# A change to a kernel

A Trainium2 kernel in Tile. Each change is traced through the code before it is run; then its result is given, and at the end why.

## The inputs

From the reference program:

~~~python
D_MODEL = 1024
BATCH = 1
SEQ = 512
DEPTH = 1
N_META = 16
GRID_W = 64
Q_BLOCK = 128
HEAD_DIM = 64
ROPE_THETA = 10000.0
EPS = 1e-6
A_HEADS = 8
A_KV_HEADS = 2
A_GROUP = A_HEADS // A_KV_HEADS
A_WIDTH = A_HEADS * HEAD_DIM
A_KV_WIDTH = A_KV_HEADS * HEAD_DIM
B_HEADS = 4
B_VDIM = 2 * HEAD_DIM
B_WIDTH = B_HEADS * B_VDIM
MIX_WIDTH = A_WIDTH + B_WIDTH
IN_WIDTH = A_WIDTH + 2 * A_KV_WIDTH + 3 * B_WIDTH
D_FF = -(-8 * D_MODEL // (3 * 256)) * 256
MLA_HEADS = 8
MLA_Q_RANK = 384
MLA_KV_RANK = 256
MLA_NOPE_DIM = 64
MLA_ROPE_DIM = 32
MLA_V_DIM = 64
MLA_QK_DIM = MLA_NOPE_DIM + MLA_ROPE_DIM
FOX_HEADS = 8
FOX_HEAD_DIM = 64
FOX_WIDTH = FOX_HEADS * FOX_HEAD_DIM
MIX_WIDTH_2 = MLA_HEADS * MLA_V_DIM + FOX_WIDTH
BLOCK_Q = 128
IN_SPLITS = (MLA_Q_RANK, MLA_KV_RANK, MLA_ROPE_DIM, FOX_WIDTH, FOX_WIDTH, FOX_WIDTH, FOX_HEADS)
IN_WIDTH_2 = sum(IN_SPLITS)
PEER_HEADS = 8
N_KEYS = 128
N_EXPERTS = N_KEYS * N_KEYS
PEER_QDIM = 256
PEER_HALF = PEER_QDIM // 2
def setup_inputs(seed=0):
    out = dict(first_inputs(seed))
    for name, value in second_inputs(seed + 1).items():
        if name != "x":
            out[name + "_2"] = value
    return out
def setup_inputs(seed=0):
    import zlib
    import numpy as np
    out = dict(_drawn_inputs(seed))
    spreads = {}
    factors = {'a_q_norm_g': 8.0,
     'a_k_norm_g': 8.0,
     'b_lambda_k1': 8.0,
     'b_lambda_q2': 8.0,
     'b_ada_2': 7.54,
     'norm1_g_2': 8.0,
     'mla_qa_g_2': 8.0,
     'mla_kva_g_2': 8.0,
     'w_uq_2': 2.899,
     'mla_q_g_2': 8.0,
     'mla_k_g_2': 8.0,
     'fox_q_g_2': 8.0,
     'fox_k_g_2': 8.0,
     'norm2_g_2': 8.0}
    for name, (base, spread) in spreads.items():
        noise = np.random.default_rng([zlib.crc32(name.encode()), seed]).standard_normal(out[name].shape)
        drawn = base * np.exp(spread * noise) if base else spread * noise
        out[name] = __import__('jax').numpy.asarray(drawn.astype(out[name].dtype))
    for name, factor in factors.items():
        out[name] = (out[name] * factor).astype(out[name].dtype)
    return out
~~~

## The kernel

This version passes the check below. Parts that the changes do not touch are left out, as marked.

~~~python
import math
from contextlib import ExitStack, contextmanager
import numpy as np
import concourse.bass as bass
import concourse.tile as tile
from concourse import mybir
F32 = mybir.dt.float32
F32R = mybir.dt.float32r
BF16 = mybir.dt.bfloat16
I32 = mybir.dt.int32
U32 = mybir.dt.uint32
AF = mybir.ActivationFunctionType
OP = mybir.AluOpType
AX = mybir.AxisListType
PSUM = bass.MemoryType.PSUM
DRAM = bass.MemoryType.DRAM
P = 128
NTOK = 512
NMETA = 16
NKEY = NTOK + NMETA
HK = NKEY // 2
EPS = 1e-6
ALL = slice(0, NTOK)
HALVES = (slice(0, 256), slice(256, 512))
# ... lines 25 to 28 left out
NROW = 6
# ... lines 30 to 38 left out
_VECS = ["ga", "gf", "g1", "g2", "bada", "gqa", "gkva", "gsub", "foxq", "foxk", "mlaq", "mlak", "bf"]
_VW = {"ga": 8, "gf": 8, "g1": 8, "g2": 8, "bada": 48, "gqa": 3, "gkva": 2, "gsub": 1, "foxq": 1, "foxk": 1,
       "mlaq": 1, "mlak": 1, "bf": 1}
# ... lines 42 to 51 left out
def _arrays(i):
    f = {k: np.asarray(v) for k, v in i.items()}
    out = {}
    xm = np.concatenate([f["x"][0], f["meta_tokens"]], axis=0).T
    out["xrows"] = xm.T
    out["xt"] = xm.reshape(2, 4, P, NKEY).transpose(0, 2, 1, 3).reshape(2, P, 4 * NKEY)
    split = np.concatenate([np.arange(0, 64, 2), np.arange(1, 64, 2)])
# ... lines 59 to 62 left out
    qb, kb, vb = heads(w, 768, 8), heads(w, 1280, 8), w[:, 1792:2304]
    parts = [np.concatenate([ka, va], 1), qa]
    for u in range(2):
        s = slice(256 * u, 256 * u + 256)
        parts += [np.concatenate([kb[:, s], vb[:, s]], 1), qb[:, s]]
    out["w_in"] = _chunks(np.concatenate([_rows(p) for p in parts], 1))
    wo = f["w_out"][0]
    out["w_out"] = np.concatenate([_chunks(np.concatenate(list(_blocks(w, 8)), 1))
                                   for w in (wo[:512], wo[512:])])
    wg, wu = _blocks(f["w_gate"][0], NF), _blocks(f["w_up"][0], NF)
    out["w_gu"] = np.concatenate([wg, wu], 2)
    wd = f["w_down"][0].reshape(2, FH, P, 8, P).transpose(2, 0, 3, 1, 4).reshape(P, 2 * 8 * FH * P)
    out["w_dn"] = _chunks(wd)
    wa = f["w_ada_2"].T.reshape(24, 2, P, 1024).transpose(0, 2, 1, 3).reshape(24, P, 2048)
# ... lines 77 to 83 stand in the diff
        s = slice(256 * u, 256 * u + 256)
        parts += [fq[:, s], np.concatenate([fk[:, s], fv[:, s]], 1)]
    out["w_in2f"] = _chunks(np.concatenate([_rows(p) for p in parts], 1))
    uq = f["w_uq_2"].reshape(3, P, 4, 192)
    ukv = f["w_ukv_2"].reshape(2, P, 4, 2, 2, 64).transpose(0, 1, 2, 4, 3, 5).reshape(2, P, 4, 256)
    out["w_mla"] = np.concatenate([uq.transpose(2, 1, 0, 3).reshape(4, P, 576),
                                   ukv.transpose(2, 1, 0, 3).reshape(4, P, 512)], 2)
    out["w_o"] = np.concatenate([_chunks(np.concatenate(list(_blocks(w, 8)), 1))
                                 for w in (f["w_o_2"][512:], f["w_o_2"][:256], f["w_o_2"][256:512])])
    out["w_pq"] = _chunks(np.concatenate(list(_blocks(f["w_pq_2"], 16)), 1))
# ... lines 94 to 98 left out
    vec = {
        "ga": _cols(f["attn_norm_g"][0]), "gf": _cols(f["ffn_norm_g"][0]), "g1": _cols(f["norm1_g_2"]),
        "g2": _cols(f["norm2_g_2"]), "bada": _cols(f["b_ada_2"]), "gqa": _cols(f["mla_qa_g_2"]),
        "gkva": _cols(f["mla_kva_g_2"]), "gsub": _cols(f["b_subln_g"][0]),
# ... lines 103 to 109 stand in the diff
            f["b_k_norm_g"][0][split], f["mla_q_g_2"][64:], f["mla_k_g_2"][64:],
            f["b_lambda_q1"][0], f["b_lambda_k1"][0], f["b_lambda_q2"][0], f["b_lambda_k2"][0]]
    out["rows"] = np.concatenate(rows)[None, :]
    out["c"] = f["c_2"].reshape(1, 1024)
    out["pos"] = f["positions_2"].reshape(4, P).T
    th = np.float32(10000.0)
    inv = th ** (-np.arange(0, 32, 2, dtype=np.float32) / np.float32(32))
    t = np.arange(NTOK)
    r, c = (t // 64).astype(np.float32), (t % 64).astype(np.float32)
    a = np.concatenate([r[:, None] * inv, c[:, None] * inv], 1)
    a = np.concatenate([a, np.zeros((NMETA, 32), np.float32)], 0)
    invb = th ** (-np.arange(0, 64, 2, dtype=np.float32) / np.float32(64))
    b = np.concatenate([np.arange(NMETA, NKEY), np.arange(NMETA)]).astype(np.float32)[:, None] * invb
    pad = np.zeros((5 * P - NKEY, 32), np.float32)
    tab = []
    for x in (a, b):
        for fn in (np.cos, np.sin):
            tab.append(np.concatenate([fn(x), pad], 0).reshape(5, P, 32).transpose(1, 0, 2).reshape(P, 160))
    out["trig"] = np.concatenate(tab, 1).astype(np.float32)
    out["invf"] = inv[None, :].astype(np.float32)
    return {k: np.ascontiguousarray(v) for k, v in out.items()}
class Stream:
# ... lines 132 to 135 left out
        self.tiles, self.parts = {}, {}
        self.nraw, self.extra = 2, None
        self.left = {}
    def add(self, ap, widths, act=None, slow=0):
# ... lines 140 to 142 left out
        for w in widths:
            self.pieces.append((e, off, w, act, slow > 0 and len(self.pieces) % slow == 0))
            off += w
        self.entries.append((ap, off))
# ... lines 147 to 152 left out
        self.tiles[e] = t
        self.loaded = e + 1
        return t
    def load(self):
        while self.loaded < len(self.entries):
# ... lines 158 to 161 left out
            if self.extra is not None and e % 3 == self.third:
# ... lines 163 to 168 left out
    def pump(self, n=99):
        nc = self.nc
        self.load()
        while n > 0 and self.split < len(self.pieces):
            j = self.split
            e, off, w, act, slow = self.pieces[j]
            if sum(p[3] is None for p in self.pieces[self.freed:j]) >= self.depth or e >= self.loaded:
                break
            src = self.tiles[e][:, off:off + w]
            if act is not None:
# ... lines 179 to 197 left out
    def free(self, j):
        self.freed = max(self.freed, j)
        while self.freed < len(self.pieces) and self.pieces[self.freed][3] is not None and self.freed < self.split:
            self.freed += 1
def _merge(main, filler):
    free = 0.0
    for c in main:
        free += c
        while free > 0:
            f = next(filler, None)
            if f is None:
                break
            free -= f
def _pipeline(n, stages):
    for i in range(n + max(l for _, l in stages)):
# ... lines 213 to 222 left out
class Program:
    def __init__(self, tc, d, out):
        self.tc, self.nc, self.d, self.out = tc, tc.nc, d, out
    def build(self):
        tc, nc = self.tc, self.nc
        with ExitStack() as ctx:
            ent = lambda **k: ctx.enter_context(tc.tile_pool(**k))
            self.cp = ent(name="cp", bufs=1)
            self.sm = ent(name="sm", bufs=24)
            self.rawp = ent(name="rawp", bufs=2)
            self.ringp = ent(name="ringp", bufs=5)
            self.mp = ent(name="mp", bufs=11)
            self.ptp = ent(name="ptp", bufs=8)
# ... lines 236 to 241 left out
        with self.tc.tile_pool(name="ph" + name, bufs=1) as self.ph:
# ... lines 243 to 253 left out
    def pt(self, shape, dt=F32, name="pt"):
        return self.ptp.tile(shape, dt, tag="pt", name=name)
    def tmp(self, shape, dt=F32, name="p"):
        return self.pp.tile(shape, dt, tag="p", name=name)
# ... lines 258 to 261 left out
    def bank(self, shape=(P, 512), name="b"):
        return self.psb.tile(list(shape), F32, tag="b", name=name)
    def bank2(self, name="s2"):
        return self.pss.tile([P, 2, 512], F32, tag="s2", name=name)
# ... lines 266 to 285 left out
    def mm3(self, out, a, b, start, stop):
        mm = self.nc.tensor.matmul
        mm(out=out, lhsT=a[0], rhs=b[0], start=start, stop=False)
        mm(out=out, lhsT=a[0], rhs=b[1], start=False, stop=False)
        mm(out=out, lhsT=a[1], rhs=b[0], start=False, stop=stop)
# ... lines 291 to 293 left out
    def constants(self):
        nc, cp, d = self.nc, self.cp, self.d
        self.ident = cp.tile([P, P], F32, name="ident")
        self.identb = cp.tile([P, P], BF16, name="identb")
        self.maskb = cp.tile([P, P], BF16, name="maskb")
# ... lines 299 to 310 left out
        self.vt = cp.tile([P, nv], F32, name="vecs")
# ... lines 312 to 317 left out
    def row(self, lo, n):
        a = self.d["rows"][0:1, lo:lo + n]
        return bass.AP(tensor=a.tensor, offset=a.offset, ap=[[0, P], [1, n]])
    def rstd_cols(self, acc, n, width, name, first=0):
        nc = self.nc
        ps = self.bank((P, 4, 96), name="ssb")
        for i in range(n):
            for j, a in enumerate(acc):
# ... lines 326 to 332 left out
    def diag(self, r, n):
        dg = self.tmp([P, n * P], name="dg")
        self.nc.vector.tensor_tensor(out=dg.rearrange("p (i q) -> p i q", i=n),
                                     in0=self.ident.unsqueeze(1).to_broadcast([P, n, P]),
                                     in1=r[:, 0:n].unsqueeze(2).to_broadcast([P, n, P]), op=OP.mult)
        return dg
    def program(self):
# ... lines 340 to 342 left out
        two = [1024, 1024]
        self.pc = pc = {}
        pc["in"] = [st.add(a, two, slow=SLOW[0] if i > 2 else 0) for i, a in enumerate(ch("w_in"))][0]
# ... lines 346 to 348 left out
        for i in range(2):
            s = slice(1024 * i, 1024 * i + 1024)
# ... lines 351 to 374 left out
        pc["in2a"] = [st.add(a, two, slow=SLOW[5] if i == 1 else 0) for i, a in enumerate(ch("w_in2a"))][0]
        pc["in2f"] = [st.add(a, two, slow=SLOW[2] if i > 2 else 0) for i, a in enumerate(ch("w_in2f"))][0]
        pc["mla"] = [st.add(a, [576, 512], slow=SLOW[3]) for a in ch("w_mla")]
        pc["o"] = [st.add(a, two, slow=SLOW[4]) for a in ch("w_o")][0]
        pc["pq"] = [st.add(a, two, slow=SLOW[6] if i > 1 else 0) for i, a in enumerate(ch("w_pq"))][0]
# ... lines 380 to 389 left out
        for i, g in enumerate(self.order):
# ... lines 391 to 404 left out
    def block1(self, xts):
        nc, st, d = self.nc, self.st, self.d
        ga = self.v["ga"]
        self.ah = [self.slot([P, 4, NKEY], F32R, name="ah") for _ in range(2)]
        self.al = [self.slot([P, 4, NKEY], F32R, name="al") for _ in range(2)]
# ... lines 410 to 412 left out
        nc.gpsimd.dma_start(out=lv, in_=self.row(4 * 64 + 64, 256).rearrange("p (a b) -> p a b", a=4))
        xrow = [self.pt([P, 1024], name="xrow") for _ in range(5)]
        for i in range(5):
            n = P if i < 4 else NMETA
# ... lines 417 to 426 left out
        self.rs1 = self.ph.tile([P, 5], F32, name="rs1")
        self.rs1q = self.ph.tile([P, 5], F32, name="rs1q")
        nc.vector.memset(self.rs1, 1.0)
        s1, v = self.small(5), self.small(5)
        for i in range(5):
            n = P if i < 4 else NMETA
# ... lines 433 to 437 left out
        for n, c in ((P, slice(0, 4)), (NMETA, slice(4, 5))):
# ... lines 439 to 441 left out
        nc.vector.scalar_tensor_tensor(out=self.rs1q, in0=self.rs1, scalar=1.0 / 64, in1=self.rs1,
                                       op0=OP.mult, op1=OP.mult)
        A, B = {"nh": 8, "dv": 64}, [{"nh": 4, "dv": 128} for _ in range(2)]
# ... lines 445 to 450 stand in the diff
        def filler():
            yield from self.proj1(A, 0, {4: constants})
            yield from self.proj1(B[0], 1)
# ... lines 454 to 464 left out
        for _ in self.filler:
# ... lines 466 to 471 left out
    def lam(self, lv):
# ... lines 473 to 477 left out
        nc.vector.reduce_sum(out=s, in_=pr, axis=AX.X)
# ... lines 479 to 481 left out
        self.nlam = self.ph.tile([P, 1], F32, name="nlam")
        nc.vector.scalar_tensor_tensor(out=self.nlam, in0=e[:, 1:2], scalar=-lam0, in1=e[:, 0:1],
                                       op0=OP.add, op1=OP.subtract)
        self.gsub = self.ph.tile([P, 1], F32, name="gsubs")
        nc.vector.tensor_scalar(out=self.gsub, in0=self.v["gsub"], scalar1=1.0 - lam0, scalar2=None, op0=OP.mult)
    def rotary_loads(self, kind, engine):
        d = self.d
        tr = self.pt([P, 2, 5, 32], name="trig")
        engine.dma_start(out=tr, in_=d["trig"][:, kind * 320:kind * 320 + 320].rearrange(
            "p (a t f) -> p a t f", a=2, t=5))
        gn = self.pt([P, 2, 64], name="gains")
        engine.dma_start(out=gn, in_=self.row(kind * 128, 128).rearrange("p (a b) -> p a b", a=2))
        return tr, gn
    def rotary_tables(self, tr, gn, new):
        nc = self.nc
        tab = new([P, 2, 2, 4, 64], name="tab")
        meta = self.ph.tile([NMETA, 1, 2, 1, 64], F32, tag="tabm", bufs=2, name="tabm")
        for n, t, tiles, qks in ((P, tab, slice(0, 4), range(2)), (NMETA, meta, slice(4, 5), range(1, 2))):
            m = tiles.stop - tiles.start
            for j, qk in enumerate(qks):
                for h in range(2):
                    g = gn[:n, qk, 32 * h:32 * h + 32].unsqueeze(1).to_broadcast([n, m, 32])
                    g2 = gn[:n, qk, 32 - 32 * h:64 - 32 * h].unsqueeze(1).to_broadcast([n, m, 32])
# ... lines 505 to 512 left out
        return lambda qk, cs, i: tab[:, qk, cs, i] if i < 4 else meta[:, 0, cs, 0]
    def rotate(self, out, src, tc_, ts, n, nh, half):
        nc = self.nc
        w = 2 * half
# ... lines 517 to 522 left out
        b = lambda t, lo, k: (t[:n, lo:lo + k].unsqueeze(1) if len(lead) == 2 else
                              t[:n, lo:lo + k].unsqueeze(1).unsqueeze(1)).to_broadcast(lead + [k])
# ... lines 525 to 527 left out
        nc.vector.tensor_tensor(out=cut(v(m2), 0, half), in0=cut(src, half, w), in1=b(ts, 0, half), op=OP.mult)
        nc.vector.tensor_tensor(out=cut(v(m2), half, w), in0=cut(src, 0, half), in1=b(ts, half, half), op=OP.mult)
        nc.gpsimd.tensor_tensor(out=out, in0=m1[:n], in1=m2[:n], op=OP.add)
    def products(self, ps, tok, n, first, width, per, last=False):
        st = self.st
        for k in range(8):
            hi, lo = st.get(first + k // per)
            s = slice((k % per) * width, (k % per) * width + width)
            a = (self.ah[k // 4][:, k % 4, tok:tok + n], self.al[k // 4][:, k % 4, tok:tok + n])
            self.mm3(ps[:n, :width], a, (hi[:, s], lo[:, s]), k == 0, k == 7)
            if last and (k + 1) % per == 0:
                st.free(first + k // per + 1)
                st.pump(1)
            yield self.tend(3 * max(width, 256) / 2400)
# ... lines 542 to 546 left out
    def head_rstd(self, sq, n, nh, by):
        nc = self.nc
        ss, v, u = self.small(nh), self.small(nh), self.small(nh)
        nc.vector.reduce_sum(out=ss[:n], in_=sq[:n], axis=AX.X)
        nc.vector.tensor_scalar(out=v[:n], in0=ss[:n], scalar1=by, scalar2=EPS, op0=OP.mult, op1=OP.add)
# ... lines 552 to 556 left out
    def transposed(self, blocks, n, dst, tok, scale=None, rows=P):
        nc = self.nc
        nb = len(blocks)
        ps = self.bank((P, nb, P), name="tps")
        for j, s in enumerate(blocks):
            nc.tensor.transpose(out=ps[:rows, j, :n], in_=s, identity=self.ident[:n, :n])
        self.evac(dst[0][:rows, :, tok:tok + n], dst[1][:rows, :, tok:tok + n], ps[:rows, :, :n], scale)
    def stacked(self, src, dst, tok):
        nc = self.nc
        ps = self.bank((P, 4, P), name="tps")
        for j, a in enumerate(self.pairs(src, P, 4)):
            nc.tensor.transpose(out=ps[:, j, :], in_=a, identity=self.ident)
        for r in (slice(0, 64), slice(64, P)):
            for g, d in enumerate(dst):
                nc.scalar.copy(out=d[r, r.start // 64:4:2, tok:tok + P], in_=ps[r, 2 * g:2 * g + 2])
        for r, o in ((slice(0, 64), slice(64, P)), (slice(64, P), slice(0, 64))):
            for g, d in enumerate(dst):
                k = slice(r.start // 64, 4, 2)
                nc.vector.tensor_tensor(out=d[o, k, tok:tok + P], in0=ps[r, 2 * g:2 * g + 2],
                                        in1=d[r, k, tok:tok + P].bitcast(F32), op=OP.subtract)
    def evac(self, hi, lo, ps, scale=None):
        nc = self.nc
        if scale is None:
# ... lines 580 to 585 left out
    def proj1(self, U, unit, then={}):
        nc, st = self.nc, self.st
        first = self.pc["in"] + (0, 6, 12)[unit]
        qfirst = first + (2 if unit == 0 else 4)
        nk = 2 if unit == 0 else 4
        dv = 128 if unit == 0 else 256
        kw = 64 * nk
        width = kw + dv
        per = 1024 // width
        nkb = 2
# ... lines 596 to 605 stand in the diff
        if unit == 0:
            U["q"] = tuple(self.slot([P, 4, NTOK], F32R, name="qt") for _ in range(2))
        else:
            qt = self.slot([P, 2, 2, NTOK], F32R, name="qt")
            U["q"] = (qt[:, 0], qt[:, 1])
        def keys(i, ps):
            n = P if i < 4 else NMETA
            ks = ps[:n, 0:kw].rearrange("p (h f) -> p h f", h=nk)
            ss = self.head_sq(ks, n, nk, 64)
            kr = self.tmp([P, 4, 64], name="kr")
            src = ks.unsqueeze(2).to_broadcast([n, 2, 2, 64]) if unit == 0 else ks
            self.rotate(kr[:n], src, tab(1, 0, i), tab(1, 1, i), n, 4, 32)
# ... lines 618 to 624 stand in the diff
                if unit == 0:
                    fo = f[:n].rearrange("p (a b) -> p a b", a=2)
                    nc.vector.tensor_scalar(out=fo, in0=u[:n, 0:2].unsqueeze(2).to_broadcast([n, 2, 2]),
                                            scalar1=r, scalar2=None, op0=OP.mult)
                else:
                    nc.vector.tensor_scalar(out=f[:n], in0=u[:n], scalar1=r, scalar2=None, op0=OP.mult)
                nc.vector.tensor_tensor(out=kr[:n], in0=kr[:n], in1=f[:n].unsqueeze(2).to_broadcast([n, 4, 64]),
                                        op=OP.mult)
            return scaled, lambda: self.transposed(self.pairs(kr, n, 2), n, U["k"], i * P)
        def queries(i, ps):
            qs = ps[:, :64 * nq].rearrange("p (h f) -> p h f", h=nq)
            ss = self.head_sq(qs, P, nq, 64)
            qr = self.tmp([P, nq, 64], name="qr")
            self.rotate(qr, qs, tab(0, 0, i), tab(0, 1, i), P, nq, 32)
            u = self.head_rstd(ss, P, nq, self.rs1q[:, i:i + 1])
            def scaled():
# ... lines 641 to 643 left out
                nc.vector.tensor_tensor(out=qr, in0=qr, in1=f.unsqueeze(2).to_broadcast([P, nq, 64]), op=OP.mult)
            def turned():
                if unit == 0:
# ... lines 647 to 652 left out
        for i in range(9):
            ps = self.bank(name="pj")
            if i < 5:
                yield from self.products(ps, i * P, P if i < 4 else NMETA, first, width, per, i == 4)
            else:
                yield from self.products(ps, (i - 5) * P, P, qfirst, qw, 1024 // qw, i == 8)
# ... lines 659 to 661 left out
            if unit > 0 or i > 1:
                st.pump(2)
    def follow(self, scaled, turned, lags):
        self.late.append([0.0, list(zip(lags, (scaled, turned)))])
    def tend(self, us):
        for e in self.late:
            e[0] += us
            if e[1][0][0] <= e[0]:
# ... lines 670 to 690 stand in the diff
        return nb
    def turn1(self, p, pt, pm, s2):
        nc = self.nc
        ps = self.bank((P, 4, P), name="tp")
        m = s2[0:NMETA, 0, HK:HK + P]
# ... lines 696 to 702 stand in the diff
        self.nc.tensor.transpose(out=ps, in_=os, identity=self.ident)
        hi, lo = self.mixed[k]
        self.evac(hi[:, t * P:t * P + P], lo[:, t * P:t * P + P], ps, scale)
    def attend1(self, A, B):
        nc = self.nc
        mm = nc.tensor.matmul
        todo = [(A, t, h, None) for t in range(4) for h in range(8)]
        todo += [(B[u], t, h, u) for u in range(2) for t in range(4) for h in range(2)]
        at = [{} for _ in todo]
        s2 = []
# ... lines 713 to 723 stand in the diff
            e["sum"] = at[i - 1]["sum"] if u is None and h % 2 else self.small(2)
            e["p"] = []
            for j, (s, nb) in enumerate(e.pop("s")):
                p = self.tmp([P, NKEY], name="prob")
                c = h % 2 if u is None else j
                nc.scalar.activation(out=p.rearrange("p (a b) -> p a b", a=2), in_=s, func=AF.Exp, bias=nb,
                                     accum_out=e["sum"][:, c:c + 1])
                e["p"].append(p)
        def combine(i):
            if todo[i][3] is None:
                return
            e = at[i]
# ... lines 736 to 741 left out
            e["r"], e["p"] = r, [p2]
        def turn(i, own, older):
            if (todo[i][3] is None) != own:
                return
# ... lines 746 to 752 stand in the diff
            e = at[i]
            k = h % 2
            if u is None:
                e["o"] = at[i - 1]["o"] if k else self.bank((P, 2, 64), name="o")
                o, c = e["o"][:, k], slice(64 * (h // 4), 64 * (h // 4) + 64)
            else:
                o, c = self.bank((P, P), name="o"), slice(128 * h, 128 * h + 128)
            for j in range(4):
                mm(out=o, lhsT=e["pt"][:, k, j, :], rhs=U["v"][:, j, c], start=j == 0, stop=False)
            mm(out=o, lhsT=e["pm"], rhs=U["vm"][:, c], start=False, stop=True)
            if u is None and k == 0:
                return
            e["os"] = os = self.ph.tile([P, P], F32, tag="os", bufs=4, name="os")
            if u is None:
                r = self.small(2)
                nc.vector.reciprocal(out=r, in_=e["sum"])
                nc.vector.tensor_tensor(out=os.rearrange("p (a b) -> p a b", a=2), in0=e.pop("o"),
                                        in1=r.unsqueeze(2).to_broadcast([P, 2, 64]), op=OP.mult)
            else:
                nc.scalar.activation(out=os, in_=o, func=AF.Copy, scale=e["r"][:, 0:1])
                sq, e["ss"] = self.tmp([P, P], name="osq"), self.small(1)
                nc.scalar.activation(out=sq, in_=os, func=AF.Square, accum_out=e["ss"])
        def norm(i):
            if todo[i][3] is None:
                return
            e = at[i]
            v, r = self.small(1), self.small(1)
            nc.vector.tensor_scalar(out=v, in0=e["ss"], scalar1=1.0 / 128, scalar2=EPS, op0=OP.mult, op1=OP.add)
            self.rsqrt(r, v, 1)
            e["r"] = r
        def normed(i):
            if todo[i][3] is None:
                return
            e = at[i]
            nc.vector.tensor_scalar(out=e["os"], in0=e["os"], scalar1=e["r"], scalar2=None, op0=OP.mult)
        def back(i):
            U, t, h, u = todo[i]
            if u is None:
                if h % 2:
                    if h // 2 not in self.mixed:
                        self.mix_tiles(0, 2)
                    self.turn_back(at[i].pop("os"), h // 2, t)
            else:
# ... lines 796 to 798 left out
                self.turn_back(at[i].pop("os"), k, t, self.gsub)
        yield from _pipeline(len(todo), [(lambda i: turn(i, False, -1), 2), (scores, 0), (lambda i: turn(i, True, -2), 2),
                                         (exps, 0), (combine, 1), (values, 4), (norm, 5), (normed, 6),
                                         (back, LAST1)])
    def out_part(self, first, ks, gate=None, done=None, parts=(ALL,), at={}):
        st = self.st
        per = 1024 // (len(ks) * P)
        for i, c in enumerate(parts):
            n_ = c.stop - c.start
            for dblk in range(8):
                hi, lo = st.get(first + dblk // per)
                ps = self.bank(name="po")[:, 0:n_]
                for n, k in enumerate(ks):
                    o = (dblk % per * len(ks) + n) * P
                    self.mm3(ps, (hi[:, o:o + P], lo[:, o:o + P]), [m[:, c] for m in self.mixed[k]],
                             n == 0, n == len(ks) - 1)
                    yield self.tend(3 * n_ / 2400)
# ... lines 816 to 818 left out
                if (i, dblk) in at:
                    at[i, dblk]()
                if dblk % per == per - 1 and i == len(parts) - 1:
                    st.free(first + dblk // per + 1)
                    if not at or dblk < 7:
                        st.pump(2)
    def add_x(self, k, ps, gate, c):
        nc, x = self.nc, self.x(k)[:, c]
        if gate is None:
# ... lines 828 to 848 left out
    def norm(self, g, shift, scale, name):
# ... lines 850 to 852 left out
        self.ah = [self.slot([P, 4, NTOK], F32R, name="ah") for _ in range(2)]
        self.al = [self.slot([P, 4, NTOK], F32R, name="al") for _ in range(2)]
# ... lines 855 to 859 left out
        def spread(h):
            rb[h] = self.bank(name="rb")[:, 0:256]
# ... lines 862 to 876 left out
        sums, diag, spread, block = norm
# ... lines 878 to 914 left out
    def ffn(self):
# ... lines 916 to 926 left out
        for half in range(2):
# ... lines 928 to 933 left out
            def products(ps, j, k):
                hi, lo = st.get(j)
                s = slice(k * P, k * P + P)
                self.mm3(ps, (hi[:, s], lo[:, s]), (self.ah[k // 4][:, k % 4, :], self.al[k // 4][:, k % 4, :]),
                         k == 0, k == 7)
# ... lines 939 to 1012 left out
        sums, diag, spread, block = self.norm1
# ... lines 1014 to 1025 left out
        U = [{} for _ in range(6)]
# ... lines 1027 to 1049 left out
        sums, diag, spread, block = self.norm2
# ... lines 1051 to 1055 left out
    def trig2(self):
# ... lines 1057 to 1070 left out
        kk = self.tmp([P, 4, 16], name="kk")
# ... lines 1072 to 1086 left out
        for qk in range(2):
# ... lines 1088 to 1098 left out
        self.gmla = self.ph.tile([P, 1], F32, name="gmla")
        nc.vector.memset(self.gmla, 1.0)
        nc.vector.tensor_tensor(out=self.gmla[0:64], in0=self.v["mlaq"][0:64], in1=self.v["mlak"][0:64], op=OP.mult)
    def compressed(self):
# ... lines 1103 to 1108 left out
        kf = self.pt([40, NTOK], name="kf")
# ... lines 1110 to 1144 left out
    def shared_key(self, kf):
        nc = self.nc
        ps = self.bank((P, 4, 40), name="kpt")
        for i in range(4):
            nc.tensor.transpose(out=ps[:, i, :], in_=kf[:, i * P:i * P + P], identity=self.ident[0:40, 0:40])
        self.kpr = self.ph.tile([P, 4, 32], F32, name="kpr")
        self.kss = self.ph.tile([P, 4], F32, name="kss")
# ... lines 1152 to 1156 left out
        nc.vector.reduce_sum(out=self.kss, in_=sq, axis=AX.X)
# ... lines 1158 to 1164 left out
        self.z = self.ph.tile([P, 4, 8], F32, name="fz")
        nc.scalar.copy(out=self.z, in_=kcf[:, :, 32:40])
    def forget(self):
        nc = self.nc
        e, u, l = (self.ph.tile([P, 4, 8], F32, name=n) for n in ("fe", "fu", "fln"))
        start = list(range(17, 2, -2))
        def series(ks):
            for k in ks:
# ... lines 1173 to 1194 left out
    def forget_sums(self):
        nc, l, tri = self.nc, self.logs, self.tri
        ps = self.bank(name="fc")[0:8]
# ... lines 1198 to 1207 left out
        self.frow = []
        for side in range(2):
            t = self.ph.tile([P, 2, NTOK], BF16, name=f"frow{side}")
# ... lines 1211 to 1215 left out
            self.frow.append(t)
    def proj_fox(self, U, unit):
        nc, st = self.nc, self.st
        first = self.pc["in2f"] + 6 * unit
        kt = self.slot([P, 2, 2, NTOK], F32R, name="kt")
        U["k"] = (kt[:, 0], kt[:, 1])
        U["v"] = self.pt([P, 4, 256], name="vt")
        qt = self.slot([P, 2, 2, NTOK], F32R, name="qt")
        U["q"] = (qt[:, 0], qt[:, 1])
        for i in range(8):
            ps = self.bank(name="pj")
            t = i % 4
            if i < 4:
                yield from self.products(ps, t * P, P, first, 256, 4, i == 3)
            else:
                yield from self.products(ps, t * P, P, first + 2, 512, 2, i == 7)
# ... lines 1232 to 1237 left out
            def scaled(n=n, u=u, by=0.125 if i < 4 else 1.0):
                if by != 1.0:
                    nc.vector.tensor_scalar(out=u, in0=u, scalar1=by, scalar2=None, op0=OP.mult)
                nc.vector.tensor_tensor(out=n, in0=n, in1=u.unsqueeze(2).to_broadcast([P, 4, 64]), op=OP.mult)
# ... lines 1242 to 1247 left out
    def proj_mla(self, U, unit):
        nc, st = self.nc, self.st
        first = self.pc["mla"][unit]
        qt, kt = self.slot([P, 2, 2, NTOK], F32R, name="qt"), self.slot([P, 2, 2, NTOK], F32R, name="kt")
        U["q"], U["k"] = (qt[:, 0], qt[:, 1]), (kt[:, 0], kt[:, 1])
        if unit % 2 == 0:
            self.vm = self.pt([P, 2, 4, 128], name="vt")
        U["v"] = self.vm[:, unit % 2]
        qh, ql = st.get(first)
        kh, kl = st.get(first + 1)
        for i in range(4):
            tk = slice(i * P, i * P + P)
            pj = self.bank(name="pj")
            ps, pk = pj[:, 0:192], pj[:, 192:448]
            for k in range(3):
                s = slice(192 * k, 192 * k + 192)
                self.mm3(ps, (self.cq[0][:, k, tk], self.cq[1][:, k, tk]), (qh[:, s], ql[:, s]), k == 0, k == 2)
            yield self.tend(0.97)
            for k in range(2):
                s = slice(256 * k, 256 * k + 256)
                self.mm3(pk, (self.ckv[0][:, k, tk], self.ckv[1][:, k, tk]), (kh[:, s], kl[:, s]), k == 0, k == 1)
            if i == 3:
                st.free(first + 2)
            q = ps.rearrange("p (h f) -> p h f", h=2)
# ... lines 1272 to 1278 stand in the diff
            self.rotate(qs[:, :, 64:96], q[:, :, 64:96], self.tab2[:, 0, 0, i], self.tab2[:, 0, 1, i], P, 2, 16)
            nc.scalar.activation(out=U["v"][:, i, :], in_=pk[:, 128:256], func=AF.Copy, scale=self.rkv[:, i:i + 1])
            v, u = self.small(4), self.small(4)
            nc.vector.reduce_sum(out=v[:, 0:2], in_=sq[:, 0:192].rearrange("p (h f) -> p h f", h=2), axis=AX.X)
            nc.vector.reduce_sum(out=v[:, 2:4], in_=sq[:, 192:320].rearrange("p (h f) -> p h f", h=2), axis=AX.X)
# ... lines 1284 to 1287 left out
            self.rsqrt(u, v, 4)
            def scaled(i=i, qs=qs, ks=ks, u=u):
                f = self.small(4)
                nc.vector.tensor_scalar(out=f[:, 0:2], in0=u[:, 0:2], scalar1=self.rq[:, i:i + 1], scalar2=96.0 ** -0.5,
# ... lines 1292 to 1305 stand in the diff
            yield self.tend(0.65)
    def attend2(self, units):
        nc = self.nc
        mm = nc.tensor.matmul
        todo = [(u, t, h) for u in range(6) for t in range(4) for h in range(4 if u < 2 else 2)]
# ... lines 1311 to 1335 stand in the diff
            s, nb = e.pop("s")
            n = (t + 1) * P
            e["sum"] = at[i - 1]["sum"] if k else self.small(2)
            e["p"] = self.tmp([P, n], name="prob")
            nc.scalar.activation(out=e["p"], in_=s, func=AF.Exp, bias=nb, accum_out=e["sum"][:, k:k + 1])
        def turn(i):
            u, t, h = todo[i]
            e, k = at[i], h % 2
            e["pt"] = at[i - 1]["pt"] if k else self.pt([P, 2, 4, P], name="pt")
            p = e.pop("p")
            ps = self.bank((P, 4, P), name="tp")
# ... lines 1347 to 1349 left out
        def values(i):
            u, t, h = todo[i]
            e, k = at[i], h % 2
            e["o"] = at[i - 1]["o"] if k else self.bank((P, 2, 64), name="ov")
            for j in range(t + 1):
                mm(out=e["o"][:, k], lhsT=e["pt"][:, k, j, :], rhs=units[u]["v"][:, j, 64 * h:64 * h + 64],
                   start=j == 0, stop=j == t)
            if k:
                r = self.small(2)
                nc.vector.reciprocal(out=r, in_=e["sum"])
                e["os"] = self.ph.tile([P, P], F32, tag="os", bufs=3, name="os")
                nc.vector.tensor_tensor(out=e["os"].rearrange("p (a b) -> p a b", a=2), in0=e["o"],
                                        in1=r.unsqueeze(2).to_broadcast([P, 2, 64]), op=OP.mult)
        def back(i):
            u, t, h = todo[i]
            if h % 2:
# ... lines 1366 to 1368 left out
                self.turn_back(at[i]["os"], k, t)
        yield from _pipeline(len(todo), [(turn, 3), (scores, 0), (exps, 0), (values, 5), (back, LAST2)])
    def peer(self):
# ... lines 1372 to 1380 left out
        pss = [self.bank(name="qp") for _ in range(4)]
        self.first_products(self.norm2, pss, pc["pq"], self.rest)
        self.iota = self.ph.tile([P, P], F32, name="iota")
        nc.gpsimd.iota(self.iota, pattern=[[1, P]], base=0, channel_multiplier=0, allow_small_or_imprecise_dtypes=True)
        self.iota16 = self.ph.tile([P, 16, 8], BF16, name="iota16")
# ... lines 1386 to 1392 left out
        def copied(j, ps):
            qp = self.tmp([P, NTOK], name="qp")
            nc.scalar.copy(out=qp, in_=ps)
            found.append((j, qp))
        for j in range(4):
            copied(j, pss[j])
        for j in range(4, 16):
            ps = self.bank(name="qp")
# ... lines 1401 to 1404 left out
            for _ in range(1 + (len(found) > 2 and j % 2)):
                self.halves(*found.pop(0), keys, val, idx)
            if j in (6, 7):
                hf.append(self.natural(j - 6))
# ... lines 1409 to 1411 left out
        self.rows = self.sparse()
# ... lines 1413 to 1416 left out
        for n, _ in enumerate(early):
# ... lines 1418 to 1420 left out
        self.yres = [self.bank(name="yres")[:, 0:TD] for _ in range(6)]
        self.yacc = [self.tmp([P, TD], name="yacc") for _ in range(2)]
        st.widen(lambda: self.slot([P, 2048], name="raw3"))
        nxt = None
        for i in range(64):
# ... lines 1426 to 1431 left out
            if i < 63:
# ... lines 1433 to 1436 left out
                elif nxt is None:
# ... lines 1438 to 1441 left out
            at = dict(zip((3, 5), todo[1:]))
            if i == 63:
                for _ in self.rows:
                    pass
                yt = [self.bank((P, 4, P), name="yt") for _ in range(2)]
# ... lines 1447 to 1449 left out
                for k in range(8):
                    self.finish(k, slice(0, NS), yt[k // 4][:, k % 4, 0:NS])
            if i < 62 and self.order[i + 2] < EARLY:
# ... lines 1453 to 1456 left out
                at[7] = at_end
            self.v_phase(i, w, at)
# ... lines 1459 to 1568 left out
    def dense_gates(self, t, ee, gt, first):
# ... lines 1570 to 1579 left out
        def ones(n):
            blk, q = todo[n]
# ... lines 1582 to 1597 left out
        for n, (blk, q) in enumerate(todo):
# ... lines 1599 to 1613 left out
    def best_sums(self, val, top, topc, t):
        nc = self.nc
        cand = self.slot([P, 8, 80], name="cand")
        s1, s2 = val[:, t, 0:16:2, :], val[:, t, 1:16:2, :]
# ... lines 1618 to 1644 left out
    def softmax(self, top, gt):
# ... lines 1646 to 1649 left out
        mx, sm, rs = self.small(32)[:, 0:n], self.small(32)[:, 0:n], self.small(32)[:, 0:n]
# ... lines 1651 to 1671 left out
    def sparse(self):
        nc = self.nc
        buf = [self.slot([P, 2, 1024], name="rows") for _ in range(NROW // 2)]
        row = [buf[i // 2][:, i % 2] for i in range(NROW)]
# ... lines 1676 to 1787 left out
~~~

## The check

Each version is built for the chip and then run in the instruction-level simulator with its race detector on. The run must end, and the outputs must be finite and agree with the reference within bounds. A version can fail by a data race, a semaphore race, a deadlock, NaN or inf, wrong values, a read of memory that it has not written, or a refusal by the build. The simulator fills memory that was never written with NaN and refuses most reads of bytes that still belong to an earlier tile. Tile gives a tile its slot at its first write; tiles of one tag take their slots in the order in which the code first writes them, while other ready work may be reordered; a deadlock over slots is found when the kernel is built.

## Change 1, to the kernel above

~~~diff
--- before.py
+++ after.py
@@ -77,7 +77,8 @@
     out["w_ada"] = wa
     w = f["w_in_2"]
     cq, ckv, kpe, fq, fk, fv, fl = np.split(w, np.cumsum([384, 256, 32, 512, 512, 512]), axis=1)
-    kf = np.concatenate([kpe, fl, np.zeros((1024, 88), w.dtype)], 1)
+    turn = np.array([0, 2, 1, 3, 4, 6, 5, 7])
+    kf = np.concatenate([kpe, fl[:, turn], np.zeros((1024, 88), w.dtype)], 1)
     out["w_in2a"] = _chunks(np.concatenate(list(_blocks(np.concatenate([cq, ckv, kf], 1), 6)), 1))
     parts = []
     for u in range(2):
@@ -103,7 +104,7 @@
         "foxq": np.tile(f["fox_q_g_2"], 2)[:, None], "foxk": np.tile(f["fox_k_g_2"], 2)[:, None],
         "mlaq": np.concatenate([f["mla_q_g_2"], np.zeros(32, np.float32)])[:, None],
         "mlak": np.concatenate([f["mla_k_g_2"], np.zeros(32, np.float32)])[:, None],
-        "bf": np.concatenate([np.zeros(32, np.float32), f["b_f_2"], np.zeros(88, np.float32)])[:, None],
+        "bf": np.concatenate([np.zeros(32, np.float32), f["b_f_2"][turn], np.zeros(88, np.float32)])[:, None],
     }
     out["vecs"] = np.concatenate([vec[n] for n in _VECS], 1)
     rows = [f["a_q_norm_g"][0][split], f["a_k_norm_g"][0][split], f["b_q_norm_g"][0][split],
@@ -445,6 +446,10 @@
         self.late = []
         self.mixed = {}
         self.at_step, self.spare = 0, 0.0
+        self.pms = [self.ph.tile([P, P], F32, name=f"pm{i}") for i in range(3)]
+        self.vms = [None] + [self.ph.tile([P, 256], F32, name=f"vm{i}") for i in range(2)]
+        for t in self.pms + self.vms[1:]:
+            nc.gpsimd.memset(t, 0.0)
         def constants():
             self.tab = self.rotary_tables(*loads1, self.pt)
             self.lam(lv)
@@ -596,10 +601,12 @@
         kt = self.slot([P, 2, nkb, NKEY], F32R, name="kt")
         U["k"] = (kt[:, 0], kt[:, 1])
         if unit == 0:
-            U["v"] = self.pt([P, 4, 128], name="vt")
+            U["v"] = self.pt([P, 5, 128], name="vt")
+            self.vms[0] = U["v"][:, 4, :]
+            nc.gpsimd.memset(self.vms[0], 0.0)
         else:
             U["v"] = self.pt([P, 4, 256], name="vt")
-        U["vm"] = self.ph.tile([NMETA, 256], F32, tag="vm", bufs=2, name="vm")
+        U["vm"] = self.vms[unit]
         tab = self.tab
         nq = U["nh"]
         nb = nq // 2
@@ -618,7 +625,7 @@
             u = self.head_rstd(ss, n, nk, self.rs1q[:n, i:i + 1])
             pv = ps[:n, kw:kw + dv]
             r = self.rs1[:n, i:i + 1]
-            v = U["v"][:, i, :] if i < 4 else U["vm"][:, :dv]
+            v = U["v"][:, i, :] if i < 4 else U["vm"][:n, :dv]
             nc.scalar.activation(out=v, in_=pv, func=AF.Copy, scale=r)
             def scaled():
                 f = self.small(4)
@@ -670,21 +677,23 @@
                 e[1].pop(0)[1]()
         self.late = [e for e in self.late if e[1]]
         return us
-    def scores1(self, U, hb, row, kb, t):
+    def scores1(self, U, hb, kb, t):
         s = self.bank2()
-        if row is None:
-            q = U["q"][hb // 4][:, hb % 4, t * P:t * P + P]
-            for c in range(2):
-                for k in range(2):
-                    self.nc.tensor.matmul(out=s[:, c, :HK], lhsT=q, rhs=U["k"][k][:, kb, c * HK:c * HK + HK],
-                                          start=k == 0, stop=k == 1)
-            return s
-        r = slice(row, row + 64)
-        q = tuple(a[r, hb, t * P:t * P + P] for a in U["q"])
+        q = U["q"][hb // 4][:, hb % 4, t * P:t * P + P]
         for c in range(2):
-            k = tuple(a[r, kb, c * HK:c * HK + HK] for a in U["k"])
-            self.mm3(s[:, c, :HK], q, k, True, True)
+            for k in range(2):
+                self.nc.tensor.matmul(out=s[:, c, :HK], lhsT=q, rhs=U["k"][k][:, kb, c * HK:c * HK + HK],
+                                      start=k == 0, stop=k == 1)
         return s
+    def scores1_pair(self, U, h, t):
+        ss = [self.bank2() for _ in range(2)]
+        for c in range(2):
+            for n, (x, y) in enumerate(((0, 0), (0, 1), (1, 0))):
+                for j, s in enumerate(ss):
+                    r = slice(64 * j, 64 * j + 64)
+                    self.nc.tensor.matmul(out=s[:, c, :HK], lhsT=U["q"][x][r, h, t * P:t * P + P],
+                                          rhs=U["k"][y][r, h, c * HK:c * HK + HK], start=n == 0, stop=n == 2)
+        return ss
     def neg_max(self, s, axis):
         nb = self.small(1)
         self.nc.vector.tensor_reduce(out=nb, in_=s, axis=axis, op=OP.max, negate=True)
@@ -696,7 +705,7 @@
         nc.tensor.transpose(out=m, in_=p[:, NTOK:NKEY], identity=self.ident)
         for j in range(4):
             nc.tensor.transpose(out=ps[:, j, :], in_=p[:, j * P:j * P + P], identity=self.ident)
-        nc.vector.tensor_copy(out=pm, in_=m)
+        nc.vector.tensor_copy(out=pm[0:NMETA], in_=m)
         nc.scalar.copy(out=pt, in_=ps)
     def turn_back(self, os, k, t, scale=None):
         ps = self.bank((P, P), name="ot")
@@ -713,11 +722,9 @@
         def scores(i):
             U, t, h, u = todo[i]
             self.require(U, t)
-            at[i]["s"] = []
-            for hb, row, kb in ([(h, None, h // 4)] if u is None else [(h, 0, h), (h, 64, h)]):
-                s = self.scores1(U, hb, row, kb, t)
-                s2.append(s)
-                at[i]["s"].append((s[:, :, :HK], self.neg_max(s[:, :, :HK], AX.XY)))
+            ss = [self.scores1(U, h, h // 4, t)] if u is None else self.scores1_pair(U, h, t)
+            s2.extend(ss)
+            at[i]["s"] = [(s[:, :, :HK], self.neg_max(s[:, :, :HK], AX.XY)) for s in ss]
         def exps(i):
             U, t, h, u = todo[i]
             e = at[i]
@@ -746,7 +753,7 @@
             e = at[i]
             k = todo[i][2] % 2
             e["pt"] = at[i - 1]["pt"] if k else self.pt([P, 2, 4, P], name="pt")
-            e["pm"] = self.ph.tile([NMETA, P], F32, tag="pm", bufs=3, name="pm")
+            e["pm"] = self.pms[i % 3]
             self.turn1(e.pop("p")[0], e["pt"][:, k], e["pm"], s2[older])
         def values(i):
             U, t, h, u = todo[i]
@@ -1272,7 +1279,8 @@
             kx = pk[:, 0:128].rearrange("p (h f) -> p h f", h=2)
             sq = self.tmp([P, 320], name="hsq")
             nc.scalar.activation(out=sq, in_=pj[:, 0:320], func=AF.Square)
-            qk = self.tmp([P, 2, 2, 96], name="qk")
+            qk = self.tmp([P, 2, 2, P], name="qk")
+            nc.gpsimd.memset(qk[:, :, :, 96:P], 0.0)
             qs, ks = qk[:, 0], qk[:, 1]
             nc.scalar.copy(out=qs[:, :, 0:64], in_=q[:, :, 0:64])
             nc.scalar.copy(out=ks[:, :, 0:64], in_=kx)
@@ -1292,14 +1300,15 @@
                                         op0=OP.mult, op1=OP.mult)
                 nc.vector.tensor_scalar(out=f[:, 2:4], in0=u[:, 2:4], scalar1=self.rkv[:, i:i + 1], scalar2=None,
                                         op0=OP.mult)
-                nc.gpsimd.tensor_tensor(out=qs, in0=qs, in1=f[:, 0:2].unsqueeze(2).to_broadcast([P, 2, 96]), op=OP.mult)
+                nc.gpsimd.tensor_tensor(out=qs[:, :, 0:96], in0=qs[:, :, 0:96],
+                                        in1=f[:, 0:2].unsqueeze(2).to_broadcast([P, 2, 96]), op=OP.mult)
                 nc.vector.tensor_tensor(out=ks[:, :, 0:64], in0=ks[:, :, 0:64],
                                         in1=f[:, 2:4].unsqueeze(2).to_broadcast([P, 2, 64]), op=OP.mult)
                 nc.vector.tensor_tensor(out=ks[:, :, 64:96], in0=self.kpr[:, i].unsqueeze(1).to_broadcast([P, 2, 32]),
                                         in1=u[:, 2:4].unsqueeze(2).to_broadcast([P, 2, 32]), op=OP.mult)
             def turned(i=i, qs=qs, ks=ks):
-                self.transposed([ks[:, j, :] for j in range(2)], P, U["k"], i * P, self.gmla[0:96], rows=96)
-                self.transposed([qs[:, j, :] for j in range(2)], P, U["q"], i * P, rows=96)
+                self.transposed([ks[:, j, :] for j in range(2)], P, U["k"], i * P, self.gmla)
+                self.transposed([qs[:, j, :] for j in range(2)], P, U["q"], i * P)
                 U["ready"] = i + 1
             self.follow(scaled, turned, LAGM)
             st.pump(2)
@@ -1311,25 +1320,40 @@
         at = [{} for _ in todo]
         def scores(i):
             u, t, h = todo[i]
-            U, k = units[u], h % 2
+            U = units[u]
             self.require(U, min(t + F0, 3) if u == 0 else t)
             n = (t + 1) * P
-            s = self.bank(name="s2")[:, :n]
             if u < 2:
-                r, blk = slice(64 * k, 64 * k + 64), h // 2
+                if h % 2 == 0:
+                    for j, s in enumerate(scores_pair(U, u, h // 2, t, n)):
+                        at[i + j]["s"] = s
+                s = at[i]["s"]
             else:
-                r, blk = slice(0, 96), h
-            q = tuple(a[r, blk, t * P:t * P + P] for a in U["q"])
-            kk = tuple(a[r, blk, 0:n] for a in U["k"])
-            mm(out=s, lhsT=q[0], rhs=kk[0], start=True, stop=False)
-            mm(out=s, lhsT=q[0], rhs=kk[1], start=False, stop=False)
-            if u < 2:
-                b = 32 * h
-                mm(out=s, lhsT=self.frow[0][b:b + 6, u, t * P:t * P + P], rhs=self.frow[1][b:b + 6, u, 0:n],
-                   start=False, stop=False)
-            mm(out=s[:, n - P:n], lhsT=self.identb, rhs=self.maskb, start=False, stop=False)
-            mm(out=s, lhsT=q[1], rhs=kk[0], start=False, stop=True)
+                s = self.bank(name="s2")[:, :n]
+                q = tuple(a[:, h, t * P:t * P + P] for a in U["q"])
+                kk = tuple(a[:, h, 0:n] for a in U["k"])
+                mm(out=s, lhsT=q[0], rhs=kk[0], start=True, stop=False)
+                mm(out=s, lhsT=q[0], rhs=kk[1], start=False, stop=False)
+                mm(out=s[:, n - P:n], lhsT=self.identb, rhs=self.maskb, start=False, stop=False)
+                mm(out=s, lhsT=q[1], rhs=kk[0], start=False, stop=True)
             at[i]["s"] = s, self.neg_max(s, AX.X)
+        def scores_pair(U, u, blk, t, n):
+            ss = [self.bank(name="s2")[:, :n] for _ in range(2)]
+            half = [slice(64 * j, 64 * j + 64) for j in range(2)]
+            tq = slice(t * P, t * P + P)
+            def products(x, y, start, stop):
+                for s, r in zip(ss, half):
+                    mm(out=s, lhsT=U["q"][x][r, blk, tq], rhs=U["k"][y][r, blk, 0:n], start=start, stop=stop)
+            products(0, 0, True, False)
+            products(0, 1, False, False)
+            for s, r in zip(ss, half):
+                b = slice(r.start + 32 * blk, r.start + 32 * blk + 6)
+                mm(out=s, lhsT=self.frow[0][b, u, tq], rhs=self.frow[1][b, u, 0:n], start=False, stop=False)
+            for rs in (half, half[::-1]):
+                for s, r in zip(ss, rs):
+                    mm(out=s[:, n - P:n], lhsT=self.identb[r], rhs=self.maskb[r], start=False, stop=False)
+            products(1, 0, False, True)
+            return ss
         def exps(i):
             u, t, h = todo[i]
             e, k = at[i], h % 2
~~~

### Trace

1. Hunks in order.
- H1, H2: host arrays; forget columns `fl` and bias `b_f_2` permuted by `turn`.
- H3: `block1` gains phase tiles `pm0..2` [128,128] and `vm0,vm1` [128,256], zeroed on GpSimd.
- H4: unit 0 `vt` (tag `pt`) becomes [128,5,128]; slice 4 is `vms[0]`, zeroed; `U["vm"]` is `vms[unit]`.
- H5: the meta values go to `U["vm"][:n, :dv]`.
- H6, H8: `scores1_pair` interleaves two 64-row groups in two `bank2` tiles (tag `s2`).
- H7, H9: `pm` is `pms[i % 3]`, rows 0:16 written.
- H10 to H12: `qk` (tag `p`) becomes [128,2,2,128], columns 96:128 zeroed; transposes use 128 rows and the whole `gmla`.
- H13: `attend2` uses `scores_pair` for u<2, two tiles of tag `b`; MLA scores contract over 128 rows.

2. H1, H2: does each head still get its own forget row? Old code read `b = 32 * h`. New code reads `r.start + 32 * blk` for head h = 2·blk + j: h=0 at 0, h=1 at 64, h=2 at 32, h=3 at 96. The quadrants at 0, 32, 64, 96 must hold heads 0, 2, 1, 3. `turn` gives columns 0,2,1,3 for unit 0 and 4,6,5,7 for unit 1, and the bias is permuted alike. Old column c of a unit landed at partition 32c, so the mapping agrees. The lines that fill `frow` are left out.

3. H3 to H5: who writes the rows the meta matmul reads? `mm(out=o, lhsT=e["pm"], rhs=U["vm"][:, c], start=False, stop=True)` now contracts over 128 partitions. `pm` rows 16:128 come from the memset; rows 0:16 from `tensor_copy(out=pm[0:NMETA], in_=m)`. `vm` rows 16:128 come from a memset; rows 0:16 from the `activation` at i=4, n=16. Zero times zero adds nothing. Unit 0: `vms[0]` is 128 wide, dv=128, c is 0:64 or 64:128. Units 1, 2: 256 wide, c is 0:128 or 128:256. All in range. GpSimd writes SBUF only, which is legal.

4. H4 size: [128,5,128] fp32 is 2560 B per partition, below `xrow` at 4096 B in the same tag, so the slot size holds. The memset moves the first write of this `vt` earlier, from `keys(0)` to the start of `proj1`. The tag has 8 slots; at that point five `xrow`, `trig`, `gains`, `lv` and `vt` can be live, which is 9, so `vt` may wait for an `xrow` release. The later `tab` waits only on `xrow` releases, whose readers do not depend on `vt`. No cycle shows in the printed lines.

5. H3 space: old `pm` 3×512 B plus `vm` 2×1024 B is 3584 B. New is 3×512 plus 2×1024, also 3584 B. `qk` grows from 1536 B to 2048 B, below `prob` at 528×4 = 2112 B in tag `p`. No growth.

6. H9: is `pms[i % 3]` overwritten before `values` reads it? A fixed tile is tracked in program order, so a wrong order gives wrong values. The stage list, up to `values`, is `turn(False)` lag 2, `scores`, `turn(True)` lag 2, `exps`, `combine` 1, `values` 4. At step s, `turn(s-2)` writes slot (s-2)%3, then `values(s-4)` reads slot (s-4)%3. Step 2: writes pm0. Step 3: pm1. Step 4: writes pm2, reads pm0. Step 5: writes pm0 for item 3, reads pm1 for item 1. Item i is read at step i+4 and overwritten at step i+5. The last of 48 items, 47, is written to pm2 at step 49 and read at step 51. The body of `_pipeline` is partly left out; the lags alone separate read and overwrite by a full step.

7. H6, H8 arithmetic: the pairs (0,0),(0,1),(1,0) are those of `mm3`: hi·hi, hi·lo, lo·hi. HK=264 fits a 512-column bank. Each c of each tile is its own bank, with `start` at n=0 only. `s2.extend(ss)` keeps the order j=0, 1, so `s2[older]` picks the same tiles as before.

8. H6 slots: do two `s2` tiles at once deadlock? Old code wrote tile 0, reduced it, then wrote tile 1, and `exps` read both afterwards, so both were live together. The new first writes come in the same order, j=0 then j=1. For B items `turn(i, False, -1)` runs before `scores` and writes into the previous tile, unchanged. Slot demand is the same.

9. H6 row tiles: j=0 uses rows 0:64 and j=1 rows 64:128, back to back. They write different tiles, hence different banks, which meets the rule in the Trainium skill, "PSUM — Partial Sum Buffer", that different row tiles must not write one bank at once.

10. H10 to H12: `qk` columns 0:64 are copied, 64:96 come from `rotate` (q) and the `kpr` product (k), 96:128 from the memset. All 128 columns are written before `turned`. `gmla` is set to 1.0 on all 128 partitions, so rows 96:128 scale zero by one. Rows 96:128 of `qt`, `kt` are zero in both parts, and the 128-row contraction equals the old one.

11. H13 hand-over: h=0 sets `at[i]["s"]` and `at[i+1]["s"]`; h=1 takes its raw tile and builds the tuple with `neg_max`. For u<2 there are 4 heads per t, so i+1 is the odd partner. Tag `b` holds one more tile for one step; its `bufs` is left out.

12. H13 mask arithmetic: s0 gets `identb[0:64]`ᵀ·`maskb[0:64]`, then `identb[64:128]`ᵀ·`maskb[64:128]`; s1 the reverse order. The sum is the full mask for both. Values are right.

13. H13 banks: do different row tiles write one bank? Issue sequence for blk=0, t=0, as (bank, rows): s0 0:64, s1 64:128 twice; `frow` s0 0:6, s1 64:70; then `for rs in (half, half[::-1])` gives s0 0:64, s1 64:128, s0 64:128, s1 0:64; then `products(1, 0)` gives s0 0:64, s1 64:128. The seventh matmul (s0, rows 0:64) and the ninth (s0, rows 64:128) write the same bytes `s[:, n-P:n]` from different row tiles, with one matmul between. The eighth and tenth do so on s1, and the ninth and eleventh again on s0. Old code had only the full-row `identb` matmul, which shares rows with its neighbours.

14. Is anything ordering them? No other engine touches these banks between them, so two TensorE instructions get queue order only. The Trainium skill, "TensorE: Matmul & The Clock Gate", states that matmuls start and end in program order but that those on different row tiles overlap, a few nanoseconds apart. The PSUM page cited in step 9 leaves the separation to software and records collisions or wrong sums. The seventh and ninth use disjoint row groups; the eighth holds rows 64:128 but starts alongside the seventh, so no semaphore guarantees the seventh has drained. This is an unordered pair of writes in one bank.

15. Weighing. Steps 2 to 12 close on values, initialisation and space. The extra `b` tile in step 11 is only a possible build deadlock on unseen lines. The cross-row-tile writes of steps 13 and 14 arise on every `scores_pair` call, first at u=0, t=0, blk=0. The forecast is a PSUM bank conflict reported as a data race.

Verdict before the run: it fails with a data race (chance of passing: 35 in 100).

### Result

The version failed with a data race.

~~~text
PsumBankConflict: PSUM bank conflict (core 0): PE WRITE(s2_7074) and the earlier PE WRITE(s2_7074) both use PSUM bank 5, partitions 0-31, and nothing orders them: the earlier instruction is PE instruction #3858 and engine PE is only synchronized with PE instructions through #3822. PSUM collision: two Tensor Engine matmuls from different row tiles (stationary operands at SBUF partitions 0 and 64, tiling mode 64x128) write the same PSUM bank quadrant (partitions 0-127 and 0-127) without ordering. The PE array runs different row tiles of one tiling mode concurrently; on trn2 this is NRT error 1004 (PSUM_COLLISION) at 4 or more fp32 columns per matmul and silently wrong sums at 1-2 columns.
Prior Instruction I-7082 :  PE Matmult out=[dt.float32@s2_7074_set:[[512, 128], [1, 128]]] in=[dt.bfloat16@maskb_84_set:[[128, 64], [1, 128]], dt.bfloat16@identb_83_set:[[128, 64], [1, 128]]] start_tensor_calc=False stop_tensor_calc=False tile_size=(64, 128) tile_position=(0, 0) ldweights=False 
Current Instruction I-7084 :  PE Matmult out=[dt.float32@s2_7074_set:[[512, 128], [1, 128]]] in=[dt.bfloat16@maskb_84_set+8192:[[128, 64], [1, 128]], dt.bfloat16@identb_83_set+8192:[[128, 64], [1, 128]]] start_tensor_calc=False stop_tensor_calc=False tile_size=(64, 128) tile_position=(64, 0) ldweights=False 
~~~

## Trying a fix

Steps 13 and 14 found this fault: I-7082 and I-7084, stationary operands at partitions 0 and 64, are the seventh and ninth matmuls, both into `s2_7074`, bank 5. Each mask must be one 128-row product; the interleaved score and forget products can stay.

~~~diff
--- before.py
+++ after.py
@@ -1350,7 +1350,6 @@
                 b = slice(r.start + 32 * blk, r.start + 32 * blk + 6)
                 mm(out=s, lhsT=self.frow[0][b, u, tq], rhs=self.frow[1][b, u, 0:n], start=False, stop=False)
-            for rs in (half, half[::-1]):
-                for s, r in zip(ss, rs):
-                    mm(out=s[:, n - P:n], lhsT=self.identb[r], rhs=self.maskb[r], start=False, stop=False)
+            for s in ss:
+                mm(out=s[:, n - P:n], lhsT=self.identb, rhs=self.maskb, start=False, stop=False)
             products(1, 0, False, True)
             return ss
~~~

Each score tile now receives 64-row products from its own half only, and one full-array mask product between them, as the passing kernel did. The sum of the mask is unchanged and no tile is added, so the build should hold. What remains is a second fault later in the run: the 32-row `frow` products beside the other modes, or the padded MLA transposes. Both read as sound, so a pass is likely. Chance of passing: 88 in 100.

The patched version passed the check.

The pass confirms that one 128-row mask product per tile cures the fault in the simulator; the patched version was not run on a chip. It gives up the side-by-side mask halves and keeps the paired score and `frow` products. "Each mask must be one 128-row product" is too strong: halves with a wait wherever a tile's row half changes, before the last score product too, would also be ordered. No run tested the other hunks alone.

## Why change 1 failed

The deciding rule stands in the message and in the Trainium skill, "PSUM — Partial Sum Buffer": different row tiles of one tiling mode may not write one bank quadrant at once, and software must separate them. At 128 columns a chip is exposed to error 1004 too (not run).

In the original kernel the mask matmul took the whole `self.identb`, so no score tile got 64-row matmuls from both halves.

The trace in hindsight. Step 13 decided it, and step 14 supplied the right rule. Step 1 numbers the hunks wrongly: the diff has twelve. What it calls H10 to H12 is the tenth and eleventh, and its H13 is the twelfth. Step 13 also leaves out one pair, the tenth with the twelfth on s1.

Step 2 rested on left-out lines: "Old column c of a unit landed at partition 32c" was inferred from the old read. Step 4's live count, step 6's loop order, step 8's slot count and step 11's `bufs` also rested on unprinted lines.

The build completed, which settles the slot deadlock doubts of steps 4, 8, 11 and 15. The other pairs that step 13 named, eighth with tenth and ninth with eleventh, went unreported, as did tenth with twelfth; the patched version has none of them. Its pass supports steps 2 to 11 in the simulator only.

To carry over. When a change splits matmuls into row tiles to run side by side, list each matmul as (PSUM bank and output quadrants, row range, tiling mode) in issue order and check that no quadrant of a bank is written from disjoint row ranges in one tiling mode without a wait or an explicit drain between the writes. For a term that contracts over all 128 rows, such as the mask, one full-row matmul is the simplest form that needs no added wait.
